# A change to a kernel

A Trainium2 kernel in Tile. Each change is traced through the code before it is run; then its result is given, and at the end why.

## The inputs

From the reference program:

~~~python
D_MODEL = 1024
BATCH = 1
SEQ = 512
DEPTH = 1
DEC_BATCH = 1
DEC_SEQ = 1024
PAST_LEN = 128
HEAD_DIM = 64
N_HEADS_DIL = 8
DIL_WIDTH = N_HEADS_DIL * HEAD_DIM
N_HEADS_GLA = 4
GLA_DK = 64
GLA_DV = 128
GLA_KEY_WIDTH = N_HEADS_GLA * GLA_DK
GLA_WIDTH = N_HEADS_GLA * GLA_DV
GLA_RANK = 16
GLA_TAU = 16.0
GLA_CHUNK = 64
DILATED_PATTERNS = ((128, 1), (512, 4), (2048, 16))
ROT_DIM = HEAD_DIM // 4
ROPE_THETA = 500000.0
D_FF = ((8 * D_MODEL // 3 + 255) // 256) * 256
EPS = 1e-6
NEG_INF = -1e30
PROJ_SPLITS = (DIL_WIDTH, DIL_WIDTH, DIL_WIDTH, GLA_KEY_WIDTH, GLA_KEY_WIDTH, GLA_WIDTH, GLA_WIDTH, 2 * GLA_RANK)
PROJ_WIDTH = sum(PROJ_SPLITS)
PROJ_OFFSETS = tuple(int(o) for o in np.cumsum(PROJ_SPLITS)[:-1])
kernel_name = "hybrid_gla_dilated_encoder"
_drawn_inputs = setup_inputs
def setup_inputs(seed: int = 0) -> dict:
    key = jax.random.key(seed)
    ks = jax.random.split(key, 16)
    f32 = jnp.float32
    nrm = lambda k, shape, scale: jax.random.normal(k, shape, f32) * scale
    gain = lambda k, n: jnp.ones((DEPTH, n), f32) + nrm(k, (DEPTH, n), 0.02)
    return {
        "x_prompt": nrm(ks[0], (BATCH, SEQ, D_MODEL), 1.0),
        "x_sample": nrm(ks[1], (DEC_BATCH, DEC_SEQ, D_MODEL), 1.0),
        "g_mix": gain(ks[2], D_MODEL),
        "w_in": nrm(ks[3], (DEPTH, D_MODEL, PROJ_WIDTH), D_MODEL ** -0.5),
        "w_gate_f": nrm(ks[4], (DEPTH, GLA_RANK, GLA_KEY_WIDTH), GLA_RANK ** -0.5),
        "b_gate_f": nrm(ks[5], (DEPTH, GLA_KEY_WIDTH), 0.1),
        "w_gate_b": nrm(ks[6], (DEPTH, GLA_RANK, GLA_KEY_WIDTH), GLA_RANK ** -0.5),
        "b_gate_b": nrm(ks[7], (DEPTH, GLA_KEY_WIDTH), 0.1),
        "g_gla": gain(ks[8], GLA_DV),
        "w_out": nrm(ks[9], (DEPTH, D_MODEL, D_MODEL), D_MODEL ** -0.5),
        "g_ffn": gain(ks[10], D_MODEL),
        "w_ffn_gate": nrm(ks[11], (DEPTH, D_MODEL, D_FF), D_MODEL ** -0.5),
        "w_ffn_up": nrm(ks[12], (DEPTH, D_MODEL, D_FF), D_MODEL ** -0.5),
        "w_ffn_down": nrm(ks[13], (DEPTH, D_FF, D_MODEL), D_FF ** -0.5),
        "g_final": jnp.ones((D_MODEL,), f32) + nrm(ks[14], (D_MODEL,), 0.02),
    }
def setup_inputs(seed=0):
    import zlib
    import numpy as np
    out = dict(_drawn_inputs(seed))
    spreads = {}
    factors = {'g_mix': 3.054,
     'b_gate_f': 3.951,
     'b_gate_b': 4.172,
     'g_gla': 6.339,
     'g_ffn': 4.206,
     'g_final': 2.873}
    for name, (base, spread) in spreads.items():
        noise = np.random.default_rng([zlib.crc32(name.encode()), seed]).standard_normal(out[name].shape)
        drawn = base * np.exp(spread * noise) if base else spread * noise
        out[name] = __import__('jax').numpy.asarray(drawn.astype(out[name].dtype))
    for name, factor in factors.items():
        out[name] = (out[name] * factor).astype(out[name].dtype)
    return out
~~~

## The kernel

This version passes the check below.

~~~python
from contextlib import ExitStack
from collections import deque
import numpy as np
import concourse.bass as bass
from concourse import mybir
from concourse.masks import make_identity
F32 = mybir.dt.float32
R32 = mybir.dt.float32r
I32 = mybir.dt.int32
AF = mybir.ActivationFunctionType
ALU = mybir.AluOpType
D = 1024
EPS = 1e-6
SEQS = [(0, 1024), (1024, 512)]
PSUM = bass.MemoryType.PSUM
def f32(ap):
    return ap.bitcast(F32)
def pa_phase(tc, x, w_in, g_mix, w_z, b_z, g_gla, c_bias, c_rope, c_tri, c_msk, catT, bcs, ident):
    nc = tc.nc
    st = ExitStack()
    E = st.enter_context
    sr = ExitStack()
    ER = sr.enter_context
    cst = E(tc.tile_pool(name="pa_c", bufs=1))
    hp = ER(tc.tile_pool(name="pa_h", bufs=8, side="right"))
    wp = ER(tc.tile_pool(name="pa_w", bufs=11, side="right"))
    rp = E(tc.tile_pool(name="pa_raw", bufs=3))
    dp = ER(tc.tile_pool(name="pa_d", bufs=1, side="right"))
    gp = E(tc.tile_pool(name="pa_g", bufs=1))
    tp = E(tc.tile_pool(name="pa_t", bufs=2))
    sp = E(tc.tile_pool(name="pa_s", bufs=3))
    pp = E(tc.tile_pool(name="pa_p", bufs=2))
    sm = E(tc.tile_pool(name="pa_sm", bufs=4))
    pj = E(tc.tile_pool(name="ps_pj", bufs=2, space=PSUM))
    psc = E(tc.tile_pool(name="ps_sc", bufs=2, space=PSUM))
    ptr = E(tc.tile_pool(name="ps_tr", bufs=2, space=PSUM))
    pv_ = E(tc.tile_pool(name="ps_pv", bufs=1, space=PSUM))
    pgl = E(tc.tile_pool(name="ps_gl", bufs=1, space=PSUM))
    V, A, G, PE = nc.vector, nc.scalar, nc.gpsimd, nc.tensor
    mh = cst.tile([128, 1], F32, name="mh")
    one = cst.tile([128, 1], F32, name="one")
    gm = cst.tile([128, 8], F32, name="gm")
    gg = cst.tile([128, 1], F32, name="gg")
    bias = cst.tile([128, 1920], F32, name="bias")
    rope = cst.tile([128, 8, 32], F32, name="rope")
    msk = cst.tile([128, 128], I32, name="msk")
    tri = cst.tile([128, 258], R32, name="tri")
    bz = cst.tile([128, 512], F32, name="bz")
    wz = cst.tile([128, 512], R32, name="wz")
    rstd = cst.tile([128, 12], F32, name="rstd")
    rstd8 = cst.tile([128, 12], F32, name="rstd8")
    V.memset(mh, -0.5)
    V.memset(one, 1.0)
    A.preload_act_table_set("natural_log_exp_and_others")
    def load_consts():
        nc.sync.dma_start(gg, g_gla)
        nc.sync.dma_start(rope, c_rope)
        nc.sync.dma_start(msk, c_msk)
        r = rp.tile([128, 512], F32, tag="raw", name="triraw")
        nc.sync.dma_start(r[:, :258], c_tri)
        A.copy(tri, r[:, :258])
        nc.sync.dma_start(bz, b_z.partition_broadcast(128))
        r = rp.tile([128, 512], F32, tag="raw", name="wzraw")
        V.memset(r, 0.0)
        for i in range(4):
            for d in range(2):
                dst = r[32 * i + 16 * d:32 * i + 16 * d + 16].rearrange("p (h d c) -> p h d c", d=2, c=64)
                nc.sync.dma_start(dst[:, :, d], w_z[d].rearrange("p (h c) -> p h c", c=64))
        A.copy(wz, r)
        V.tensor_tensor(wz[64:128], r[64:128], f32(wz)[64:128], op=ALU.subtract)
        nc.sync.dma_start(bias, c_bias)
    now = [0]
    tasks = {}
    def later(n, fn):
        tasks.setdefault(now[0] + n, []).append(fn)
    hh, hl, xin = {}, {}, {}
    def x_load(s, t):
        T = SEQS[s][0] // 128 + t
        xr = sp.tile([128, D], F32, tag="sc", name="xr")
        nc.sync.dma_start(xr, x[T * 128:(T + 1) * 128, :])
        xin[s, t] = xr
    def x_prep(s, t):
        T = SEQS[s][0] // 128 + t
        xr = xin.pop((s, t))
        h = hp.tile([128, 8, 128], R32, tag="hh", name="hh")
        l = hp.tile([128, 8, 128], R32, tag="hl", name="hl")
        hh[s, t], hl[s, t] = h, l
        for j in range(2):
            p = psc.tile([128, 4, 128], F32, tag="sc", name="pxt")
            for k in range(4):
                PE.transpose(p[:, k, :], xr[:, (4 * j + k) * 128:(4 * j + k + 1) * 128], ident)
            js = slice(4 * j, 4 * j + 4)
            A.copy(h[:, js], p)
            V.tensor_tensor(l[:, js], p, f32(h[:, js]), op=ALU.subtract)
        ss = sm.tile([128, 1], F32, tag="ss", name="ss")
        A.activation(xr, xr, AF.Square, accum_out=ss)
        ms = sm.tile([128, 1], F32, tag="ms", name="ms")
        G.tensor_scalar(ms, ss, 1.0 / D, EPS, op0=ALU.mult, op1=ALU.add)
        G.tensor_tensor(rstd[:, T:T + 1], ms, mh, op=ALU.pow)
        G.tensor_scalar(rstd8[:, T:T + 1], rstd[:, T:T + 1], 0.125, 1.0, op0=ALU.mult, op1=ALU.mult)
    W = {}
    def load_w(s, g, k, r=None):
        n = 416 if g == 0 else 384
        if r is None:
            r = rp.tile([128, 512], F32, tag="raw", name="wraw")
        nc.sync.dma_start(r[:, :n], w_in[g][:, k, :])
        h = wp.tile([128, 416], R32, tag="wh", name="wh")
        l = wp.tile([128, 416], R32, tag="wl", name="wl")
        A.activation(h[:, :n], r[:, :n], AF.Copy, scale=gm[:, k:k + 1])
        V.scalar_tensor_tensor(l[:, :n], r[:, :n], gm[:, k:k + 1], f32(h)[:, :n], op0=ALU.mult, op1=ALU.subtract)
        W[s, g, k] = (h, l)
    hs = {}
    def gates(s, t, ps):
        t0, S = SEQS[s]
        T = t0 // 128 + t
        g = tp.tile([128, 128], F32, tag="g32", bufs=1, name="g32")
        A.activation(g.rearrange("p (a b) -> p a b", a=4), ps[:, None, 384:416].to_broadcast([128, 4, 32]),
                     AF.Copy, scale=rstd[:, T:T + 1])
        bz_, bl_ = (pp, "pth"), (pp, "ptl")
        if s == 0 and t == 2:
            bz_, bl_ = (gp, "gqT"), (gp, "gat")
        if s == 0 and t == 3:
            bz_, bl_ = (gp, "gv"), (gp, "gr")
        def a():
            p = ptr.tile([128, 512], F32, tag="tr", name="ptr")
            PE.transpose(p[:, :128], g, ident)
            gs = tp.tile([128, 128], R32, tag="gs", bufs=1, name="gs")
            A.copy(gs, p[:, :128])
            for r in (32, 96):
                V.tensor_tensor(gs[r:r + 32], p[r:r + 32, :128], f32(gs)[r:r + 32], op=ALU.subtract)
            later(2, lambda: b(gs))
        def b(gs):
            zt = bz_[0].tile([128, 2, 512], F32, tag=bz_[1], name="zt")
            z, m = zt[:, 0], zt[:, 1]
            at = bl_[0].tile([128, 2, 512], R32, tag=bl_[1], name="lat")
            ah, al = at[:, 0], at[:, 1]
            p = ptr.tile([128, 512], F32, tag="tr", name="ptr")
            PE.matmul(p, lhsT=gs, rhs=wz, start=True, stop=True)
            V.tensor_tensor(z, p, bz, op=ALU.add)
            V.tensor_scalar(m, z, 0.0, None, op0=ALU.min)
            V.scalar_tensor_tensor(z, m, 2.0, z, op0=ALU.mult, op1=ALU.subtract)
            A.activation(z, z, AF.Exp)
            A.activation(z, z, AF.Ln, bias=one)
            G.tensor_tensor(z, m, z, op=ALU.subtract)
            A.copy(ah, z)
            G.tensor_tensor(al, z, f32(ah), op=ALU.subtract)
            later(9 if s == 0 and t < 4 else 6, lambda: c(m, ah, al))
        def c(m, ah, al):
            p = ptr.tile([128, 512], F32, tag="tr", name="ptr")
            for d in range(2):
                v4 = lambda q: q.rearrange("p (h d c) -> p h d c", d=2, c=64)[:, :, d]
                PE.matmul(v4(p), lhsT=tri[:, 128 * d:128 * d + 128], rhs=v4(ah), start=True, stop=False)
                PE.matmul(v4(p), lhsT=tri[:, 128 * d:128 * d + 128], rhs=v4(al), start=False, stop=True)
            A.copy(m, p)
            nc.sync.dma_start(bcs[t0 + t * 128:t0 + t * 128 + 128, :], m)
            p = ptr.tile([128, 512], F32, tag="tr", name="ptr")
            for i, q in enumerate((ah, al)):
                PE.matmul(p[0:2], lhsT=tri[:, 256:258], rhs=q, start=(i == 0), stop=(i == 1))
            hr = rp.tile([128, 512], F32, tag="raw", name="hr")[0:2]
            V.tensor_copy(hr, p[0:2])
            nc.sync.dma_start(hs[s][2 * t:2 * t + 2], hr)
            if t == S // 128 - 1:
                later(4, lambda: rhos(s))
        later(1, a)
    rho = {}
    def rhos(s):
        n = SEQS[s][1] // 128
        r = gp.tile([128, 4, 16], F32, tag="rho", name="rho")
        p = ptr.tile([128, 512], F32, tag="tr", name="ptr")
        for h in range(4):
            PE.transpose(p[:, 16 * h:16 * h + 2 * n], hs[s][0:2 * n, 128 * h:128 * h + 128], ident[0:2 * n, 0:2 * n])
        p3 = p[:, 0:64].rearrange("p (h c) -> p h c", h=4)
        V.tensor_copy(r[:, :, :2 * n], p3[:, :, :2 * n])
        r4 = r.rearrange("p h (t c) -> p h t c", c=2)
        V.tensor_tensor(r4[:, :, :n - 1, 0], r4[:, :, :n - 1, 1], r4[:, :, 1:n, 0], op=ALU.add)
        A.activation(r4[:, :, :n - 1, 0], r4[:, :, :n - 1, 0], AF.Exp)
        rho[s] = r4[:, :, :, 0]
    dil = {}
    def d_new(s, g):
        qk = dp.tile([128, 4, 1024], R32, tag="qk", name="qk")
        kl = dp.tile([128, 2, 1024], R32, tag="kl", name="kl")
        v = dp.tile([128, 8, 2, 128], R32, tag="v", name="v")
        dil[s, g] = (qk, kl, v)
    def d_evac(s, g, t, ps):
        T = SEQS[s][0] // 128 + t
        qk, kl, v = dil[s, g]
        a = tp.tile([128, 4, 2, 64], F32, tag="qk32", name="qk32")
        A.activation(a, ps[:, :256].rearrange("p (a d) -> p a d", d=64)[:, :, None, :].to_broadcast([128, 4, 2, 64]),
                     AF.Copy, scale=rstd[:, T:T + 1])
        a = a.rearrange("p a b d -> p (a b) d")
        pv3 = ps[:, 256:384].rearrange("p (h d) -> p h d", d=64)
        A.activation(v[:, t, :, 0:64], pv3, AF.Copy, scale=rstd[:, T:T + 1])
        V.scalar_tensor_tensor(v[:, t, :, 64:128], pv3, rstd[:, T:T + 1], f32(v[:, t, :, 0:64]),
                               op0=ALU.mult, op1=ALU.subtract)
        x16 = a[:, :, 0:16]
        w = tp.tile([128, 8, 16], F32, tag="rw", bufs=1, name="rw")
        cs = rope[:, t, :]
        R = G if s == 0 and g == 0 else V
        R.tensor_tensor(w[:, :, 0:8], a[:, :, 8:16], cs[:, None, 16:24].to_broadcast([128, 8, 8]), op=ALU.mult)
        R.tensor_tensor(w[:, :, 8:16], a[:, :, 0:8], cs[:, None, 24:32].to_broadcast([128, 8, 8]), op=ALU.mult)
        R.tensor_tensor(x16, x16, cs[:, None, 0:16].to_broadcast([128, 8, 16]), op=ALU.mult)
        R.tensor_tensor(x16, x16, w, op=ALU.add)
        def tr():
            p = ptr.tile([128, 4, 128], F32, tag="tr", name="ptr")
            for i in range(4):
                PE.transpose(p[:, i, :], a[:, 2 * i:2 * i + 2, :].rearrange("p a b -> p (a b)"), ident)
            sl = slice(t * 128, t * 128 + 128)
            A.copy(qk[:, :, sl], p)
            V.tensor_tensor(kl[:, :, sl], p[:, 2:4], f32(qk[:, 2:4, sl]), op=ALU.subtract)
            V.tensor_tensor(qk[64:128, 0:2, sl], p[64:128, 0:2], f32(qk[64:128, 0:2, sl]), op=ALU.subtract)
        later(4, tr)
    def attend(s, g):
        t0, S = SEQS[s]
        n = S // 128
        qk, kl, v = dil[s, g]
        units = [(h, t) for h in range(2) for t in range(n)]
        N = len(units)
        scs, pt = {}, {}
        def sc_(j):
            h, t = units[j]
            qs = qk[:, h, t * 128:t * 128 + 128]
            sc = sp.tile([128, 1024], F32, tag="sc", name="sc")
            mx = sm.tile([128, 2], F32, tag="mx", name="mx")
            for c in range(S // 512):
                p = psc.tile([128, 512], F32, tag="sc", name="psc")
                cs = slice(512 * c, 512 * c + 512)
                PE.matmul(p, lhsT=qs, rhs=qk[:, 2 + h, cs], start=True, stop=False)
                PE.matmul(p, lhsT=qs, rhs=kl[:, h, cs], start=False, stop=True)
                o = 896 - 128 * t + 512 * c
                V.tensor_tensor_reduce(sc[:, cs], p, bias[:, o:o + 512], scale=1.0, scalar=-3e38,
                                       op0=ALU.add, op1=ALU.max, accum_out=mx[:, c:c + 1])
            nm = sm.tile([128, 1], F32, tag="nm", name="nm")
            if S > 512:
                V.tensor_scalar(nm, mx[:, 0:1], mx[:, 1:2], -0.125, op0=ALU.max, op1=ALU.mult)
            else:
                V.tensor_scalar(nm, mx[:, 0:1], -0.125, None, op0=ALU.mult)
            l = sm.tile([128, 1], F32, tag="l", name="l")
            A.activation(sc[:, :S], sc[:, :S], AF.Exp, bias=nm, scale=0.125, accum_out=l)
            rl = sm.tile([128, 1], F32, tag="rl", name="rl")
            V.reciprocal(rl, l)
            G.tensor_scalar(sc[:, :S], sc[:, :S], rl, 1.0, op0=ALU.mult, op1=ALU.mult)
            scs[j] = sc
        def tr_(j):
            sc = scs.pop(j)
            i = j % 2
            if i == 0:
                for jj in range(n // 4):
                    pt[j // 2, jj] = (pp.tile([128, 4, 256], R32, tag="pth", name="pth"),
                                      pp.tile([128, 4, 256], R32, tag="ptl", name="ptl"))
            for jj in range(n // 4):
                p = ptr.tile([128, 4, 128], F32, tag="tr", name="ptr")
                for k in range(4):
                    PE.transpose(p[:, k, :], sc[:, (4 * jj + k) * 128:(4 * jj + k) * 128 + 128], ident)
                a, b = pt[j // 2, jj]
                a = a[:, :, i * 128:i * 128 + 128]
                A.copy(a, p)
                V.tensor_tensor(b[:, :, i * 128:i * 128 + 128], p, f32(a), op=ALU.subtract)
        def pv(m):
            h, t = units[2 * m]
            head = 2 * (g // 2) + h
            p = pv_.tile([128, 256], F32, tag="pv", name="pv")
            for k in range(n):
                a, b = pt[m, k // 4]
                PE.matmul(p, lhsT=v[:, k, h, :], rhs=a[:, k % 4, :], start=(k == 0), stop=False)
                PE.matmul(p, lhsT=v[:, k, h, :], rhs=b[:, k % 4, :], start=False, stop=(k == n - 1))
            o = tp.tile([64, 256], F32, tag="oT", name="oT")
            A.copy(o, p[64:128])
            V.tensor_tensor(o, p[0:64], o, op=ALU.add)
            nc.sync.dma_start(catT[64 * head:64 * head + 64, t0 + 128 * t:t0 + 128 * t + 256], o)
        for j in range(N + 3):
            if j < N:
                sc_(j)
            if j >= 4 and j % 2 == 0:
                pv((j - 4) // 2)
            if 2 <= j < N + 2:
                tr_(j - 2)
            yield
    gl = {}
    def g_new(s, g):
        d = {}
        for nm in ("qT", "at", "v", "r", "S"):
            d[nm] = gp.tile([128, 8, 128], F32, tag="g" + nm, name="g" + nm)
        gl[s, g] = d
    e_t = {}
    def g_gate(s, g, t):
        t0 = SEQS[s][0]
        hd = g // 2
        e = tp.tile([128, 2, 2, 64], F32, tag="e", name="e")
        nc.sync.dma_start(e[:, 1], bcs[t0 + t * 128:t0 + t * 128 + 128, hd * 128:hd * 128 + 128]
                          .rearrange("t (d c) -> t d c", d=2))
        A.activation(e[:, 0], e[:, 1], AF.Exp)
        A.activation(e[:, 1], e[:, 1], AF.Exp, scale=-1.0)
        e_t[s, g, t] = e
    def g_evac(s, g, t, ps):
        t0, S = SEQS[s]
        T = t0 // 128 + t
        n = S // 128
        hd = g // 2
        d = gl[s, g]
        e = e_t.pop((s, g, t))
        qi = tp.tile([128, 2, 64], F32, tag="qi", name="qi")
        ki = tp.tile([128, 2, 64], F32, tag="ki", name="ki")
        V.scalar_tensor_tensor(qi, ps[:, None, 0:64].to_broadcast([128, 2, 64]), rstd8[:, T:T + 1], e[:, 0],
                               op0=ALU.mult, op1=ALU.mult)
        V.scalar_tensor_tensor(ki, ps[:, None, 64:128].to_broadcast([128, 2, 64]), rstd[:, T:T + 1], e[:, 1],
                               op0=ALU.mult, op1=ALU.mult)
        A.activation(d["v"][:, t], ps[:, 128:256], AF.Copy, scale=rstd[:, T:T + 1])
        A.activation(d["r"][:, t], ps[:, 256:384], AF.Copy, scale=rstd[:, T:T + 1])
        kT = tp.tile([128, 128], F32, tag="kT", name="kT")
        qT = d["qT"][:, t]
        def tr():
            p = ptr.tile([128, 512], F32, tag="tr", name="ptr")
            PE.transpose(p[:, 0:128], qi.rearrange("p a b -> p (a b)"), ident)
            PE.transpose(p[:, 128:256], ki.rearrange("p a b -> p (a b)"), ident)
            A.copy(qT, p[:, 0:128])
            V.tensor_copy(kT, p[:, 128:256])
            later(2, att)
        def att():
            p = pgl.tile([128, 512], F32, tag="gl", name="pgl")
            pb = ptr.tile([128, 512], F32, tag="tr", name="ptr")
            PE.matmul(p[:, 128:256], lhsT=ki.rearrange("p a b -> p (a b)"), rhs=d["v"][:, t], start=True, stop=True)
            PE.matmul(p[:, 0:128], lhsT=kT[0:64], rhs=qT[0:64], start=True, stop=True)
            PE.matmul(pb[:, 0:128], lhsT=kT[64:128], rhs=qT[64:128], start=True, stop=True)
            at = d["at"][:, t]
            Sx = d["S"]
            u = gp.tile([128, 8, 128], F32, tag="gu", name="gu") if t == 0 else d["u"]
            d["u"] = u
            r = rho.get(s)
            A.copy(u[64:128, t], p[64:128, 128:256])
            if t == 0:
                A.copy(u[0:64, 0], p[0:64, 128:256])
            else:
                V.scalar_tensor_tensor(u[0:64, t], u[0:64, t - 1], r[0:64, hd, t - 1:t], p[0:64, 128:256],
                                       op0=ALU.mult, op1=ALU.add)
                G.tensor_scalar(Sx[0:64, t], u[0:64, t - 1], r[0:64, hd, t - 1:t], 1.0, op0=ALU.mult, op1=ALU.mult)
            A.copy(at, p[:, 0:128])
            V.copy_predicated(at, msk, pb[:, 0:128])
        later(4, tr)
    def g_scan(s, g):
        n = SEQS[s][1] // 128
        hd = g // 2
        d = gl[s, g]
        u, Sx = d["u"], d["S"]
        r = rho[s]
        for t in range(n - 2, -1, -1):
            G.tensor_scalar(Sx[64:128, t], u[64:128, t + 1], r[64:128, hd, t:t + 1], 1.0, op0=ALU.mult, op1=ALU.mult)
            if t > 0:
                G.tensor_tensor(u[64:128, t], u[64:128, t], Sx[64:128, t], op=ALU.add)
    def g_silu(s, g, c):
        rr = gl[s, g]["r"][:, 4 * c:4 * c + 4].rearrange("p a b -> p (a b)")
        zt = pp.tile([128, 2, 512], F32, tag="pth", name="zt")
        z, m = zt[:, 0], zt[:, 1]
        V.tensor_scalar(m, rr, 0.0, None, op0=ALU.min)
        V.scalar_tensor_tensor(z, m, 2.0, rr, op0=ALU.mult, op1=ALU.subtract)
        A.activation(z, z, AF.Exp)
        A.activation(z, z, AF.Ln, bias=one)
        V.tensor_tensor(z, m, z, op=ALU.subtract)
        A.activation(z, z, AF.Exp)
        G.tensor_tensor(rr, rr, z, op=ALU.mult)
    def g_out(s, g, t):
        t0, S = SEQS[s]
        n = S // 128
        hd = g // 2
        d = gl[s, g]
        p = psc.tile([128, 512], F32, tag="sc", name="pgo")
        PE.matmul(p[:, 0:128], lhsT=d["at"][:, t], rhs=d["v"][:, t], start=True, stop=False)
        r0 = 64 if t == 0 else 0
        r1 = 64 if t == n - 1 else 128
        PE.matmul(p[:, 0:128], lhsT=d["qT"][r0:r1, t], rhs=d["S"][r0:r1, t], start=False, stop=True)
        sq = tp.tile([128, 128], F32, tag="gsq", bufs=3, name="gsq")
        ss = sm.tile([128, 1], F32, tag="ss", name="ss")
        A.activation(sq, p[:, 0:128], AF.Square, accum_out=ss)
        ms = sm.tile([128, 1], F32, tag="ms", name="ms")
        rs = sm.tile([128, 1], F32, tag="rs", name="rs")
        G.tensor_scalar(ms, ss, 1.0 / 128, EPS, op0=ALU.mult, op1=ALU.add)
        G.tensor_tensor(rs, ms, mh, op=ALU.pow)
        V.scalar_tensor_tensor(sq, p[:, 0:128], rs, d["r"][:, t], op0=ALU.mult, op1=ALU.mult)
        def tr():
            p = ptr.tile([128, 512], F32, tag="tr", name="ptr")
            PE.transpose(p[:, 0:128], sq, ident)
            o = tp.tile([128, 128], F32, tag="goT", name="goT")
            A.activation(o, p[:, 0:128], AF.Copy, scale=gg)
            nc.sync.dma_start(catT[512 + 128 * hd:512 + 128 * hd + 128, t0 + 128 * t:t0 + 128 * t + 128], o)
        later(2, tr)
    att = [None, 0.0, 0.0]
    def att_steps():
        if att[0] is None:
            return
        att[2] += att[1]
        while att[2] >= 1.0 and att[0] is not None:
            att[2] -= 1.0
            if next(att[0], "end") == "end":
                att[0] = None
    def att_drain():
        while att[0] is not None:
            if next(att[0], "end") == "end":
                att[0] = None
    def tick():
        for fn in tasks.pop(now[0], ()):
            fn()
        att_steps()
        now[0] += 1
    steps = [(s, g) for s in range(2) for g in range(8)]
    x_load(0, 0)
    nc.sync.dma_start(gm, g_mix)
    x_prep(0, 0)
    big = [pp.tile([128, 2, 512], F32, tag="pth", name="wraw2") for _ in range(2)]
    raws = [None, None, big[0][:, 0], big[0][:, 1], big[1][:, 0], big[1][:, 1], None, None]
    for k in range(8):
        load_w(0, 0, k, raws[k])
    x_load(0, 1)
    x_load(0, 2)
    load_consts()
    for si, (s, g) in enumerate(steps):
        t0, S = SEQS[s]
        n = S // 128
        cols = 416 if g == 0 else 384
        nxt = steps[si + 1] if si + 1 < len(steps) else None
        if g == 0:
            hs[s] = gp.tile([16, 512], F32, tag="hs", name="hs")
        if g % 2 == 0:
            d_new(s, g)
        else:
            g_new(s, g)
            g_gate(s, g, 0)
            N = 2 * n + 3
            q = 4 * n
            def start(s=s, g=g, N=N, q=q):
                att[0], att[1], att[2] = attend(s, g - 1), N / (q - 7.0), 0.0
            later(6, start)
        if g % 2 == 0 and si > 0:
            ps_, pg = steps[si - 1]
            m = SEQS[ps_][1] // 128
            later(7, lambda ps_=ps_, pg=pg: g_scan(ps_, pg))
            for c in range(m // 4 - 1, -1, -1):
                later(4, lambda ps_=ps_, pg=pg, c=c: g_silu(ps_, pg, c))
            sp_ = 3 if n == 8 and m == 8 else 2 if m == 4 else 1
            for i in range(m):
                later((10 if m == 8 else 9) + sp_ * i, lambda ps_=ps_, pg=pg, t=m - 1 - i: g_out(ps_, pg, t))
        def mm(ps, t, k):
            wh, wl = W[s, g, k]
            a, b = hh[s, t], hl[s, t]
            for i, (l_, r_) in enumerate(((a, wh), (a, wl), (b, wh))):
                PE.matmul(ps[:, :cols], lhsT=l_[:, k, :], rhs=r_[:, :cols],
                          start=(k == 0 and i == 0), stop=(k == 7 and i == 2))
        for t in range(n):
            ps = pj.tile([128, 512], F32, tag="pj", name="pj")
            if s == 0 and g == 0:
                if t + 3 < n:
                    x_load(0, t + 3)
            for qd in range(4):
                for k in (2 * qd, 2 * qd + 1):
                    mm(ps, t, k)
                if s == 0 and g == 0 and qd == 3 and t + 1 < n:
                    x_prep(0, t + 1)
                if qd == 3:
                    if g % 2 == 0:
                        if t == 0:
                            att_drain()
                        if g == 0:
                            gates(s, t, ps)
                        d_evac(s, g, t, ps)
                    else:
                        g_evac(s, g, t, ps)
                        if t + 1 < n:
                            g_gate(s, g, t + 1)
                tick()
                if nxt:
                    j = 4 * (t - (n - 2)) + qd
                    if t == n - 2 and qd >= 1:
                        load_w(*nxt, qd - 1)
                    elif t == n - 1 and qd >= 1:
                        load_w(*nxt, qd + 2)
            if s == 0 and g == 7:
                if 3 <= t < 7:
                    x_load(1, t - 3)
                if t >= 4:
                    x_prep(1, t - 4)
        if nxt:
            for k in (6, 7):
                load_w(*nxt, k)
    att_drain()
    sr.close()
    yield pj
    s, g = steps[-1]
    while tasks:
        tick()
        yield
    g_scan(s, g)
    g_silu(s, g, 0)
    yield
    yield
    for t in range(3, -1, -1):
        g_out(s, g, t)
        tick()
        yield
        tick()
        yield
    while tasks:
        tick()
        yield
    st.close()
NF = 22
NT = 12
def of_phase(tc, x, catT, w_out, g_ffn, wg, wu, wd, g_fin, y, ident, before):
    nc = tc.nc
    V, A, G, PE = nc.vector, nc.scalar, nc.gpsimd, nc.tensor
    pj = next(before)
    sx = ExitStack()
    so = ExitStack()
    xr_p = sx.enter_context(tc.tile_pool(name="of_xr", bufs=1, side="right", reuse_waits="tile"))
    ct = so.enter_context(tc.tile_pool(name="of_ct", bufs=2, side="right", reuse_waits="tile"))
    wo = so.enter_context(tc.tile_pool(name="of_wo", bufs=1, side="right", reuse_waits="tile"))
    sw = ExitStack()
    wr = sw.enter_context(tc.tile_pool(name="of_wr", bufs=5, side="right", reuse_waits="tile"))
    x2 = [xr_p.tile([128, D], F32, name=f"x2_{i}") for i in range(2)]
    woh, cat = {}, {}
    def load_wo(k):
        raw = wr.tile([128, D], F32, tag="wraw", name="wraw")
        nc.sync.dma_start(raw, w_out[k])
        h = wo.tile([128, D], R32, name=f"woh{k}")
        l = wo.tile([128, D], R32, name=f"wol{k}")
        A.copy(h, raw)
        V.tensor_tensor(l, raw, f32(h), op=ALU.subtract)
        woh[k] = (h, l)
    def load_cat(t):
        raw = ct.tile([128, 8, 128], F32, tag="craw", bufs=1, name="craw")
        nc.sync.dma_start(raw, catT.rearrange("(k p) t -> p k t", p=128)[:, :, t * 128:(t + 1) * 128])
        h = ct.tile([128, 8, 128], R32, tag="ch", name="ch")
        l = ct.tile([128, 8, 128], R32, tag="cl", name="cl")
        A.copy(h, raw)
        V.tensor_tensor(l, raw, f32(h), op=ALU.subtract)
        cat[t] = (h, l)
    def o_mm(t, ps, k0, k1):
        h, l = cat[t]
        for k in range(k0, k1):
            wh, wl = woh[k]
            for i, (a, b) in enumerate(((h, wh), (h, wl), (l, wh))):
                for j in range(2):
                    PE.matmul(ps[j], lhsT=a[:, k, :], rhs=b[:, j * 512:(j + 1) * 512],
                              start=(k == 0 and i == 0), stop=(k == 7 and i == 2))
        if k1 == 8:
            for j in range(2):
                xs = x2[t][:, j * 512:(j + 1) * 512]
                V.tensor_tensor(xs, ps[j], xs, op=ALU.add)
    load_wo(0)
    load_cat(0)
    for k in range(1, 8):
        load_wo(k)
    sw.close()
    load_cat(1)
    for t in range(2):
        nc.sync.dma_start(x2[t], x[t * 128:(t + 1) * 128, :])
    work = [(t, k) for t in range(2) for k in range(8)]
    ps = None
    nb = 0
    for _ in before:
        nb += 1
        if nb > 3 and work:
            t, k = work.pop(0)
            if k == 0:
                ps = [pj.tile([128, 512], F32, tag="pj", name="pso") for _ in range(2)]
            o_mm(t, ps, k, k + 1)
    st = ExitStack()
    E = st.enter_context
    og = E(tc.tile_pool(name="of_g", bufs=2, reuse_waits="tile"))
    small = E(tc.tile_pool(name="of_small", bufs=4, reuse_waits="tile"))
    hpl = E(tc.tile_pool(name="of_h", bufs=1, reuse_waits="tile"))
    psA = E(tc.tile_pool(name="psA", bufs=4, space=PSUM, reuse_waits="tile"))
    psB = E(tc.tile_pool(name="psB", bufs=4, space=PSUM, reuse_waits="tile"))
    mh = small.tile([128, 1], F32, name="mh2", bufs=1)
    V.memset(mh, -0.5)
    x2 += [hpl.tile([128, D], F32, name=f"x2_{i}") for i in range(2, NT)]
    hh = [hpl.tile([128, 8, 512], R32, name=f"hh{i}") for i in range(2)]
    hl = [hpl.tile([128, 8, 512], R32, name=f"hl{i}") for i in range(2)]
    gB = og.tile([128, D], F32, tag="g", bufs=1, name="gB")
    for t in range(2, 4):
        nc.sync.dma_start(x2[t], x[t * 128:(t + 1) * 128, :])
    nc.sync.dma_start(gB, g_ffn.partition_broadcast(128))
    def rms(t, gain, out):
        ss = small.tile([128, 1], F32, tag="ss", name="ss")
        A.activation(out, x2[t], AF.Square, accum_out=ss)
        ms = small.tile([128, 1], F32, tag="ms", name="ms")
        G.tensor_scalar(ms, ss, 1.0 / D, EPS, op0=ALU.mult, op1=ALU.add)
        r = small.tile([128, 1], F32, tag="rs", name="rs")
        G.tensor_tensor(r, ms, mh, op=ALU.pow)
        V.scalar_tensor_tensor(out, x2[t], r, gain, op0=ALU.mult, op1=ALU.mult)
    h2 = {}
    def o_norm(t):
        h2[t] = og.tile([128, D], F32, tag="h2", bufs=3, name="h2")
        rms(t, gB, h2[t])
    def o_tr(t, j):
        s = h2[t]
        b, o = divmod(t, 4)
        ps = psB.tile([128, 4, 128], F32, tag="b", name="pst")
        for k in range(4):
            PE.transpose(ps[:, k, :], s[:, (4 * j + k) * 128:(4 * j + k + 1) * 128], ident)
        dh = hh[b][:, 4 * j:4 * j + 4, o * 128:(o + 1) * 128]
        dl = hl[b][:, 4 * j:4 * j + 4, o * 128:(o + 1) * 128]
        A.copy(dh, ps)
        V.tensor_tensor(dl, ps, f32(dh), op=ALU.subtract)
    for t, k in work:
        if k == 0:
            ps = [pj.tile([128, 512], F32, tag="pj", name="pso") for _ in range(2)]
        o_mm(t, ps, k, k + 1)
    for t in range(2):
        o_norm(t)
    for t in range(2, NT):
        if t == 2:
            load_cat(2)
        if t + 1 < NT:
            load_cat(t + 1)
        if t + 2 < NT:
            nc.sync.dma_start(x2[t + 2], x[(t + 2) * 128:(t + 3) * 128, :])
        ps = [psA.tile([128, 512], F32, tag="a", name="pso") for _ in range(2)]
        o_mm(t, ps, 0, 8)
        if t < 8:
            o_norm(t)
        if t - 2 < 8:
            o_tr(t - 2, 0)
            o_tr(t - 2, 1)
    so.close()
    sf = ExitStack()
    wp = sf.enter_context(tc.tile_pool(name="fw", bufs=3, side="right", reuse_waits="tile"))
    dp = sf.enter_context(tc.tile_pool(name="fd", bufs=3, side="right", reuse_waits="tile"))
    ap_ = sf.enter_context(tc.tile_pool(name="fa", bufs=2, side="right", reuse_waits="tile"))
    h3 = sf.enter_context(tc.tile_pool(name="of_h3", bufs=1, side="right", reuse_waits="tile"))
    hh.append(h3.tile([128, 8, 512], R32, name="hh2"))
    hl.append(h3.tile([128, 8, 512], R32, name="hl2"))
    W = {}
    def load_gu(f, which):
        raw = wp.tile([128, 8, 128], F32, tag="raw", name="raw")
        nc.sync.dma_start(raw, (wg if which == 0 else wu)[f])
        h = wp.tile([128, 8, 128], R32, tag="gh", name="gh")
        l = wp.tile([128, 8, 128], R32, tag="gl", name="gl")
        A.copy(h, raw)
        G.tensor_tensor(l, raw, f32(h), op=ALU.subtract)
        W[f, which] = (h, l)
    def load_d(f):
        raw = wp.tile([128, D], F32, tag="raw", name="raw")
        nc.sync.dma_start(raw, wd[f])
        r = []
        for j in range(2):
            h = dp.tile([128, 512], R32, tag="dh", name="dh")
            l = dp.tile([128, 512], R32, tag="dl", name="dl")
            rr = raw[:, j * 512:(j + 1) * 512]
            A.copy(h, rr)
            G.tensor_tensor(l, rr, f32(h), op=ALU.subtract)
            r.append((h, l))
        W[f, 2] = r
    act = {}
    def gu(f, tb, extra=()):
        pss = []
        ex = list(extra)
        for w in range(2):
            ps = psA.tile([128, 512], F32, tag="a", name="psg")
            wh, wl = W[f, w]
            for k in range(8):
                for i, (a, b) in enumerate(((wh, hh), (wh, hl), (wl, hh))):
                    PE.matmul(ps, lhsT=a[:, k, :], rhs=b[tb][:, k, :], start=(k == 0 and i == 0),
                              stop=(k == 7 and i == 2))
                if k in (3, 7) and ex:
                    ex.pop(0)()
            pss.append(ps)
        s = ap_.tile([128, 512], F32, tag="s", name="s")
        A.activation(s, pss[0], AF.Silu)
        V.tensor_tensor(s, pss[1], s, op=ALU.mult)
        h = ap_.tile([128, 512], R32, tag="ah", name="ah")
        l = ap_.tile([128, 512], R32, tag="al", name="al")
        A.copy(h, s)
        V.tensor_tensor(l, s, f32(h), op=ALU.subtract)
        act[f, tb] = (h, l)
    def dn(f, tb):
        h, l = act.pop((f, tb))
        for o in range(4):
            for j in range(2):
                dh, dl = W[f, 2][j]
                ps = psB.tile([128, 512], F32, tag="b", name="psd")
                sl = slice(o * 128, (o + 1) * 128)
                PE.matmul(ps, lhsT=h[:, sl], rhs=dh, start=True, stop=False)
                PE.matmul(ps, lhsT=h[:, sl], rhs=dl, start=False, stop=False)
                PE.matmul(ps, lhsT=l[:, sl], rhs=dh, start=False, stop=True)
                xs = x2[tb * 4 + o][:, j * 512:(j + 1) * 512]
                V.tensor_tensor(xs, ps, xs, op=ALU.add)
            if f == NF - 1:
                t = tb * 4 + o
                out = og.tile([128, D], F32, tag="h2", bufs=3, name="yo")
                rms(t, gF, out)
                nc.sync.dma_start(y[t * 128:(t + 1) * 128, :], out)
    load_gu(0, 0)
    load_gu(0, 1)
    prev = None
    for f in range(NF):
        for tb in range(3):
            if f == 0 and tb < 2:
                ts = range(8 + 2 * tb, 10 + 2 * tb)
                for t in ts:
                    o_norm(t)
                gu(f, tb, [lambda t=t, j=j: o_tr(t, j) for t in ts for j in range(2)])
            elif f == 0 and tb == 2:
                gu(f, tb)
                gF = og.tile([128, D], F32, tag="g", bufs=1, name="gF")
                nc.sync.dma_start(gF, g_fin.partition_broadcast(128))
            else:
                gu(f, tb)
            if tb == 0:
                load_d(f)
            if prev:
                dn(*prev)
            prev = (f, tb)
            if f + 1 < NF and tb >= 1:
                load_gu(f + 1, tb - 1)
    dn(*prev)
    sf.close()
    st.close()
    sx.close()
def consts():
    f=np.float32
    d=np.arange(1920)[None,:]-896-np.arange(128)[:,None]
    ad=abs(d)
    m=(ad<=64).astype(int)+((d%4==0)&(ad<=256))+((d%16==0)&(ad<=1024))
    bias=np.where(m>0,8*np.log(np.maximum(m,1)),-1e30).astype(f)
    inv=(np.float64(500000.0)**(-np.arange(0,16,2)/16.0)).astype(f)
    ang=np.arange(1024,dtype=f)[:,None]*inv[None,:]
    c=np.cos(ang.astype(np.float64)); s=np.sin(ang.astype(np.float64))
    rope=np.concatenate([c,c,-s,s],1).astype(f).reshape(8,128,32).transpose(1,0,2)
    i=np.arange(128)
    tf=((i[:,None]<=i[None,:]).astype(f)-(i[:,None]<=63).astype(f))/16
    tb=((i[:,None]>=i[None,:]).astype(f)-(i[:,None]>=64).astype(f))/16
    hi=np.stack([(i<64),(i>=64)],1).astype(f)/16
    tri=np.concatenate([tf,tb,hi],1).astype(f)
    msk=(i[:,None]>i[None,:]).astype(np.int32)
    return bias,np.ascontiguousarray(rope),tri,msk
def layout_win(w):
    w=w.reshape(8,128,3104).transpose(1,0,2)
    q,k,v=w[...,0:512],w[...,512:1024],w[...,1024:1536]
    qa,ka=w[...,1536:1792],w[...,1792:2048]
    va,ra,gl=w[...,2048:2560],w[...,2560:3072],w[...,3072:3104]
    out=[]
    for i in range(4):
        a=slice(128*i,128*i+128); b=slice(64*i,64*i+64)
        p=[q[...,a],k[...,a],v[...,a]]
        if i==0: p.append(gl)
        out.append(np.ascontiguousarray(np.concatenate(p,-1)))
        out.append(np.ascontiguousarray(np.concatenate([qa[...,b],ka[...,b],va[...,a],ra[...,a]],-1)))
    return out
def encoder_layer(tc, a, y):
    with tc.tile_pool(name="ident", bufs=1) as c:
        ident = c.tile([128, 128], F32, name="ident")
        make_identity(tc.nc, ident)
        catT = tc.dram_tile([1024, 1536], F32, name="catT")
        bcs = tc.dram_tile([1536, 512], F32, name="bcs")
        with tc.manual_schedule(engines={mybir.EngineType.PE}):
            pa = pa_phase(tc, a["x"], [a[f"w_in{i}"] for i in range(8)], a["g_mix"], a["w_z"], a["b_z"],
                          a["g_gla"], a["c_bias"], a["c_rope"], a["c_tri"], a["c_msk"], catT, bcs, ident)
            of_phase(tc, a["x"], catT, a["w_out"], a["g_ffn"], a["w_gate"], a["w_up"], a["w_down"],
                     a["g_final"], y, ident, pa)
def layout(i):
    x = np.concatenate([i["x_sample"][0], i["x_prompt"][0]], 0)
    bias, rope, tri, msk = consts()
    a = {
        "x": x,
        "g_mix": i["g_mix"][0].reshape(8, 128).T,
        "w_z": np.stack([i["w_gate_f"][0], i["w_gate_b"][0]]),
        "b_z": np.stack([i["b_gate_f"][0].reshape(4, 64), i["b_gate_b"][0].reshape(4, 64)], 1).reshape(512),
        "g_gla": i["g_gla"][0].reshape(128, 1),
        "w_out": i["w_out"][0].reshape(8, 128, 1024),
        "g_ffn": i["g_ffn"][0],
        "w_gate": i["w_ffn_gate"][0].reshape(8, 128, 22, 128).transpose(2, 1, 0, 3),
        "w_up": i["w_ffn_up"][0].reshape(8, 128, 22, 128).transpose(2, 1, 0, 3),
        "w_down": i["w_ffn_down"][0].reshape(22, 128, 1024),
        "g_final": i["g_final"],
        "c_bias": bias, "c_rope": rope, "c_tri": tri, "c_msk": msk,
    }
    for j, w in enumerate(layout_win(i["w_in"][0])):
        a[f"w_in{j}"] = w
    return {k: np.ascontiguousarray(v) for k, v in a.items()}
def kernel(**inputs):
    import concourse.bacc as _bacc
    import concourse.tile as _tile
    from concourse.bass_utils import run_bass_kernel_spmd as _run
    arrays = layout({k: np.asarray(v) for k, v in inputs.items()})
    nc = _bacc.Bacc("TRN2", target_bir_lowering=False, num_devices=1, dynamic_dma_scratch_size=1024)
    args = {
        k: nc.dram_tensor(f"in_{k}", v.shape, mybir.dt.from_np(v.dtype), kind="ExternalInput").ap()
        for k, v in arrays.items()
    }
    y = nc.dram_tensor("out_y", (1536, 1024), F32, kind="ExternalOutput").ap()
    with _tile.TileContext(nc) as tc:
        encoder_layer(tc, args, y)
    r = _run(nc, [{f"in_{k}": v for k, v in arrays.items()}], core_ids=[0])
    out = r.results[0]["out_y"]
    return out[1024:].reshape(1, 512, 1024), out[:1024].reshape(1, 1024, 1024)
~~~

## The check

Each version is built for the chip and then run in the instruction-level simulator with its race detector on. The run must end, and the outputs must be finite and agree with the reference within bounds. A version can fail by a data race, a semaphore race, a deadlock, NaN or inf, wrong values, a read of memory that it has not written, or a refusal by the build. The simulator fills memory that was never written with NaN and refuses most reads of bytes that still belong to an earlier tile. Tile gives a tile its slot at its first write; tiles of one tag take their slots in the order in which the code first writes them, while other ready work may be reordered; a deadlock over slots is found when the kernel is built.

## Change 1, to the kernel above

~~~diff
--- before.py
+++ after.py
@@ -15,6 +15,8 @@
 PSUM = bass.MemoryType.PSUM
 def f32(ap):
     return ap.bitcast(F32)
+K = dict(a0=2, a=2, b0=2, b=2, c0=9, c=7, rho=4, tr0=5, tr=4, gtr=4, att0=4, att=2, as0=7, as1=6, sub=7.0,
+         sub1=7.0, scan=7, silu=4, silud=0, go8=10, go4=9, sp88=3, spm4=2, sp48=1, gotr=2, xq0=3, xq=1, xt=0, x1l=3, x1p=4, x1q=3, dt=2, dpv=4, w0=1, ropeG=0)
 def pa_phase(tc, x, w_in, g_mix, w_z, b_z, g_gla, c_bias, c_rope, c_tri, c_msk, catT, bcs, ident):
     nc = tc.nc
     st = ExitStack()
@@ -128,7 +130,7 @@
             A.copy(gs, p[:, :128])
             for r in (32, 96):
                 V.tensor_tensor(gs[r:r + 32], p[r:r + 32, :128], f32(gs)[r:r + 32], op=ALU.subtract)
-            later(2, lambda: b(gs))
+            later(K["b0"] if s == 0 else K["b"], lambda: b(gs))
         def b(gs):
             zt = bz_[0].tile([128, 2, 512], F32, tag=bz_[1], name="zt")
             z, m = zt[:, 0], zt[:, 1]
@@ -144,7 +146,7 @@
             G.tensor_tensor(z, m, z, op=ALU.subtract)
             A.copy(ah, z)
             G.tensor_tensor(al, z, f32(ah), op=ALU.subtract)
-            later(9 if s == 0 and t < 4 else 6, lambda: c(m, ah, al))
+            later(K["c0"] if s == 0 and t < 4 else K["c"], lambda: c(m, ah, al))
         def c(m, ah, al):
             p = ptr.tile([128, 512], F32, tag="tr", name="ptr")
             for d in range(2):
@@ -160,8 +162,8 @@
             V.tensor_copy(hr, p[0:2])
             nc.sync.dma_start(hs[s][2 * t:2 * t + 2], hr)
             if t == S // 128 - 1:
-                later(4, lambda: rhos(s))
-        later(1, a)
+                later(K["rho"], lambda: rhos(s))
+        later(K["a0"] if s == 0 else K["a"], a)
     rho = {}
     def rhos(s):
         n = SEQS[s][1] // 128
@@ -195,7 +197,7 @@
         x16 = a[:, :, 0:16]
         w = tp.tile([128, 8, 16], F32, tag="rw", bufs=1, name="rw")
         cs = rope[:, t, :]
-        R = G if s == 0 and g == 0 else V
+        R = G if (s == 0 or K["ropeG"]) and g == 0 else V
         R.tensor_tensor(w[:, :, 0:8], a[:, :, 8:16], cs[:, None, 16:24].to_broadcast([128, 8, 8]), op=ALU.mult)
         R.tensor_tensor(w[:, :, 8:16], a[:, :, 0:8], cs[:, None, 24:32].to_broadcast([128, 8, 8]), op=ALU.mult)
         R.tensor_tensor(x16, x16, cs[:, None, 0:16].to_broadcast([128, 8, 16]), op=ALU.mult)
@@ -208,7 +210,7 @@
             A.copy(qk[:, :, sl], p)
             V.tensor_tensor(kl[:, :, sl], p[:, 2:4], f32(qk[:, 2:4, sl]), op=ALU.subtract)
             V.tensor_tensor(qk[64:128, 0:2, sl], p[64:128, 0:2], f32(qk[64:128, 0:2, sl]), op=ALU.subtract)
-        later(4, tr)
+        later(K["tr0"] if g == 0 else K["tr"], tr)
     def attend(s, g):
         t0, S = SEQS[s]
         n = S // 128
@@ -267,13 +269,13 @@
             A.copy(o, p[64:128])
             V.tensor_tensor(o, p[0:64], o, op=ALU.add)
             nc.sync.dma_start(catT[64 * head:64 * head + 64, t0 + 128 * t:t0 + 128 * t + 256], o)
-        for j in range(N + 3):
+        for j in range(N - 1 + K["dpv"]):
             if j < N:
                 sc_(j)
-            if j >= 4 and j % 2 == 0:
-                pv((j - 4) // 2)
-            if 2 <= j < N + 2:
-                tr_(j - 2)
+            if j >= K["dpv"] and (j - K["dpv"]) % 2 == 0:
+                pv((j - K["dpv"]) // 2)
+            if K["dt"] <= j < N + K["dt"]:
+                tr_(j - K["dt"])
             yield
     gl = {}
     def g_new(s, g):
@@ -314,7 +316,7 @@
             PE.transpose(p[:, 128:256], ki.rearrange("p a b -> p (a b)"), ident)
             A.copy(qT, p[:, 0:128])
             V.tensor_copy(kT, p[:, 128:256])
-            later(2, att)
+            later(K["att0"] if g == 1 and t < min(4, n - 1) else K["att"], att)
         def att():
             p = pgl.tile([128, 512], F32, tag="gl", name="pgl")
             pb = ptr.tile([128, 512], F32, tag="tr", name="ptr")
@@ -335,7 +337,7 @@
                 G.tensor_scalar(Sx[0:64, t], u[0:64, t - 1], r[0:64, hd, t - 1:t], 1.0, op0=ALU.mult, op1=ALU.mult)
             A.copy(at, p[:, 0:128])
             V.copy_predicated(at, msk, pb[:, 0:128])
-        later(4, tr)
+        later(K["gtr"], tr)
     def g_scan(s, g):
         n = SEQS[s][1] // 128
         hd = g // 2
@@ -381,7 +383,7 @@
             o = tp.tile([128, 128], F32, tag="goT", name="goT")
             A.activation(o, p[:, 0:128], AF.Copy, scale=gg)
             nc.sync.dma_start(catT[512 + 128 * hd:512 + 128 * hd + 128, t0 + 128 * t:t0 + 128 * t + 128], o)
-        later(2, tr)
+        later(K["gotr"], tr)
     att = [None, 0.0, 0.0]
     def att_steps():
         if att[0] is None:
@@ -423,20 +425,20 @@
         else:
             g_new(s, g)
             g_gate(s, g, 0)
-            N = 2 * n + 3
+            N = 2 * n - 1 + K["dpv"]
             q = 4 * n
             def start(s=s, g=g, N=N, q=q):
-                att[0], att[1], att[2] = attend(s, g - 1), N / (q - 7.0), 0.0
-            later(6, start)
+                att[0], att[1], att[2] = attend(s, g - 1), N / (q - K["sub" if s == 0 else "sub1"]), 0.0
+            later(K["as0"] if s == 0 and g == 1 else K["as1"], start)
         if g % 2 == 0 and si > 0:
             ps_, pg = steps[si - 1]
             m = SEQS[ps_][1] // 128
-            later(7, lambda ps_=ps_, pg=pg: g_scan(ps_, pg))
+            later(K["scan"], lambda ps_=ps_, pg=pg: g_scan(ps_, pg))
             for c in range(m // 4 - 1, -1, -1):
-                later(4, lambda ps_=ps_, pg=pg, c=c: g_silu(ps_, pg, c))
-            sp_ = 3 if n == 8 and m == 8 else 2 if m == 4 else 1
+                later(K["silu"] + K["silud"] * (m // 4 - 1 - c), lambda ps_=ps_, pg=pg, c=c: g_silu(ps_, pg, c))
+            sp_ = K["sp88"] if n == 8 and m == 8 else K["spm4"] if m == 4 else K["sp48"]
             for i in range(m):
-                later((10 if m == 8 else 9) + sp_ * i, lambda ps_=ps_, pg=pg, t=m - 1 - i: g_out(ps_, pg, t))
+                later((K["go8"] if m == 8 else K["go4"]) + sp_ * i, lambda ps_=ps_, pg=pg, t=m - 1 - i: g_out(ps_, pg, t))
         def mm(ps, t, k):
             wh, wl = W[s, g, k]
             a, b = hh[s, t], hl[s, t]
@@ -451,7 +453,7 @@
             for qd in range(4):
                 for k in (2 * qd, 2 * qd + 1):
                     mm(ps, t, k)
-                if s == 0 and g == 0 and qd == 3 and t + 1 < n:
+                if s == 0 and g == 0 and qd == (K["xq0"] if t == 0 else K["xq"]) and t + 1 < n:
                     x_prep(0, t + 1)
                 if qd == 3:
                     if g % 2 == 0:
@@ -464,6 +466,11 @@
                         g_evac(s, g, t, ps)
                         if t + 1 < n:
                             g_gate(s, g, t + 1)
+                if s == 0 and g == 7:
+                    if K["x1l"] <= t < K["x1l"] + 4 and qd == K["x1q"]:
+                        x_load(1, t - K["x1l"])
+                    if K["x1p"] <= t < K["x1p"] + 4 and qd == K["x1q"]:
+                        x_prep(1, t - K["x1p"])
                 tick()
                 if nxt:
                     j = 4 * (t - (n - 2)) + qd
@@ -471,11 +478,6 @@
                         load_w(*nxt, qd - 1)
                     elif t == n - 1 and qd >= 1:
                         load_w(*nxt, qd + 2)
-            if s == 0 and g == 7:
-                if 3 <= t < 7:
-                    x_load(1, t - 3)
-                if t >= 4:
-                    x_prep(1, t - 4)
         if nxt:
             for k in (6, 7):
                 load_w(*nxt, k)
~~~

### Trace

**Step 1. The hunks.**
- `K`: a table of delays.
- `a`→`b`: stays 2.
- `b`→`c`: stays 9 for s=0, t<4, otherwise 6→7. Touches `zt`/`lat` (tags `pth`, `ptl`), `bcs`, `hs`, `hr`.
- `rhos` delay stays 4. `gates`→`a` goes 1→2 (`g32`, bufs=1).
- `R`: `ropeG=0`, unchanged.
- `d_evac`→`tr`: 4→5 for g=0 (`qk32`, bufs=2; `qk`, `kl`).
- `attend` loop: `dpv=4`, `dt=2`, identical.
- GLA `tr`→`att`: 2→4 for g=1, t<min(4,n-1) (`ki`, `kT`, bufs=2; `rho`, `gu`).
- `gtr=4`, `gotr=2`: unchanged.
- `start`: 6→7 for s=0, g=1. N and rate unchanged.
- Scan, silu and out delays: unchanged.
- `x_prep(0,t+1)` moves from qd=3 to qd=1 for t≥1 (`pxt`, `hh`, `hl`, `rstd`).
- `x_load(1,·)` and `x_prep(1,·)` move from after the qd=3 tick to before it.

**Step 2. The clock.** Tick 4t+qd, counted from g=0 of each sequence. For s=0, g=1 starts at 32. For s=1, g=1 starts at 16. Code at (t,qd) ahead of `tick()` is emitted before that tick's tasks. Tasks run in registration order, then `att_steps`. PE order is the emission order (`manual_schedule`).

**Step 3. Gate chain, s=0.** `gates` runs at 4t+3, `a` at 4t+5, `b` at 4t+7. `c` runs at 16, 20, 24, 28 for t<4, and at 4t+14 = 30, 34, 38, 42 for t≥4. `rhos(0)` runs at 46.
- `g32`: written at 4t+3, read by `a` at 4t+5, rewritten at 4t+7. One slot suffices.
- `pth`/`ptl`, two slots: b(0)=7, b(1)=11, b(4)=23 after c(0)=16, b(5)=27 after c(1)=20, b(6)=31 after c(4)=30, b(7)=35 after c(5)=34. Each release is emitted earlier.
- t=2, 3 borrow `gqT`, `gat`, `gv`, `gr`, released at c(2)=24 and c(3)=28. The g=1 tiles are first written from 35.

**Step 4. Is `bcs` written before `g_gate` reads it, s=0?** `g_gate(0,1,0)` comes at the start of 32, and c(0)=16. `g_gate(t+1)` comes at 35+4t. Row 5 is read at 51 with c(5)=34, and row 7 at 59 with c(7)=42. Every write is earlier.

**Step 5. The same for s=1.** c(t)=4t+14: 14, 18, 22, 26. The reads are row 0 at the start of 16, row 1 at 19, row 2 at 23 and row 3 at 27. The margin is one tick, on the right side.
- `pth`: `g_silu(0,7,c)` takes two `zt` at tick 4 with no PE use.
- b(0)=7, b(1)=11, b(2)=15 after c(0)=14, b(3)=19 after c(1)=18.
- The earlier attention was drained at tick 3.

**Step 6. Is `rho` present for `att`, s=0?** `r = rho.get(s)` is used for t≥1. `g_evac` runs at 35+4t and `tr` at 39+4t. `att` runs at 43+4t for t<4: att(0)=43, att(1)=47. `rhos(0)`=46 precedes 47. For t≥4, att(4)=57 follows att(3)=55, so `u[0:64,t-1]` is written first.

**Step 7. The same for s=1.** `rhos` = 26+4 = 30. `g_evac` runs at 19+4t and `tr` at 23+4t. att(0)=27, att(1)=31, att(2)=35, att(3)=35+2=37. 30 precedes 31, and `g_scan` at 32+7=39 follows 37.
- `rhos(1)` rewrites tag `rho` after the last s=0 reader, `g_scan(0,7)` at 7.
- `hs[1]` is first written at 14, long after `rhos(0)`.

**Step 8. Does the longer `att` delay exhaust `ki` (two slots)?** `ki(t)` is written at 35+4t and last read by the matmul in att(t) at 43+4t. `ki(t+2)` is written in `g_evac` at 43+4t, emitted before that tick's tasks. So its write waits on a release by a PE instruction emitted later. A cycle needs a PE instruction ahead of att(t) that waits on something held by `ki(t+2)`.
- Tick 43 (t=0): `tr(1)` was registered at 39 in `g_evac`, before att(0), so PE runs tr(1) then att(0). tr(1) needs `qi(1)`, `ki(1)` and a `ptr` slot.
- att(0) needs `ki(0)`, `v`, `kT(0)`, `qT(0)`, `pgl` and a `ptr` slot.
- `ptr` slots are released by copies on ScalarE and VectorE such as `V.tensor_copy(kT, p[:, 128:256])`. Only PE is under manual order, so these ready instructions may be placed ahead of the blocked `ki(2)` write.
- `kT(1)` takes the second `kT` slot. `kT(2)` at 47 follows att(0).
- `ki(2)` holds `pj(2)`, which is next needed by mm(t=4) at 48, after att(0).
- `g_gate(3)` needs the slot of `e(1)`, freed by `ki(1)`. `e(2)` is wanted for `e(4)` at 47.

No cycle forms. At 47 and 51 the pattern repeats. `ki(5)` at 55 waits on att(3) at 55, and `ki(6)` at 59 follows att(4)=57. For s=1, `ki(2)` at 27 waits on att(0)=27 and `ki(3)` at 31 on att(1)=31, in the same way.

**Step 9. `qk32` with delay 5.** a(t) is written at 4t+3 and read by `tr` at 4t+8. a(t+2) is written at 4t+11, so two slots suffice.

**Step 10. Is `qk` complete before `attend`, s=0?** tr(7) is at 36. `start` is at 39 with rate 19/25=0.76, so the first step is at 40. The order holds. The remaining steps are drained at g=2, t=0.
- `pth`: steps j=0 at 40, j=1 at 41, j=2 at 42 (sum 3.04). At 42, c(7) runs as a task before `att_steps`. `tr_(0)` needs two `pth` and two `ptl` slots, freed by c(6)=38 and c(7)=42, both emitted earlier. The count is tight but in order.

**Step 11. The same for s=1.** tr(3) is at 15+5=20. `start` is at 22 with rate 11/9=1.22: j=0 at 22, j=1 at 23, j=2 at 24, j=3 at 25, j=4 and j=5 at 26 (sum 6.11).
- `tr_(0)` at 24 needs one `pth` slot, freed by c(2)=22.
- The second pair is taken in `tr_(2)` at j=4, tick 26. c(3)=26 is a task and comes first, and `pv(0)` precedes it as well.

**Step 12. `x_prep(0,t+1)` at 4t+1.**
- `xin[0,t+1]` exists: t=1 needs x(2), loaded at the start, and later ones come from `x_load(0,t+3)`.
- With three `sc` slots, x(t+3) at 4t reuses the slot of x(t), prepared at 4(t-1)+1, or at 3 for t=1.
- `rstd[:,t+1]` is written before its read at 4t+7.
- `psc` has no other user in s=0, g=0.

**Step 13. `x_prep(1,·)` before the tick.**
- x(1,t-3) is loaded at t=3..6 and prepared at t=4..7, load preceding prep by one tile.
- `hh(1,t-4)` reuses the slot of `hh(0,t-4)`, whose last matmuls were emitted at tile t-4.
- `xr` shares `sc` with the running attention, where two `sc` tiles are live between steps. At one tick x(k+1) is loaded before x(k) is prepared, which can make four tiles for three slots. The load then waits for x_prep(k)'s transposes and Square, which need only x(k). It is not consumed until four ticks later.
- `sc_(j)` needs a slot before `tr_(j-2)` on PE only for its VectorE evacuation. Its two score matmul groups take both `psc` slots, and `tr_(j-2)` follows them and frees an `sc` slot. Both `psc` slots are released by `pxt` copies and earlier evacuations that were emitted before.
- The exact slot hand-out by the scheduler is not in the printed lines.

**Step 14. Weighing.** Every moved read has its writer emitted earlier, and no operand or pool size changes. The riskiest new access is the write of `ki(t+2)` emitted ahead of `att(t)`. It is closed by `manual_schedule(engines={mybir.EngineType.PE})` fixing only PE, with no earlier PE instruction depending on it. The `sc` pressure in g=7 is the second risk. Both would show as a deadlock at build. A pass is expected.

Verdict before the run: it passes the check (chance of passing: 66 in 100).

### Result

The version passed the check.

## Why change 1 passed

A near version read memory that it had not written, or went out of bounds:

~~~text
RuntimeError: Attempt to read data for sbuf tensor gu_8181 (id: 1328) accessed memory that's potentially conflicting with
  - gu_6290 (line 326, 
~~~

From that version to this one (the hunks that bear on the fault; 11 others are left out):

~~~diff
--- before.py
+++ after.py
@@ -16,4 +16,6 @@
 def f32(ap):
     return ap.bitcast(F32)
+K = dict(a0=2, a=2, b0=2, b=2, c0=9, c=7, rho=4, tr0=5, tr=4, gtr=4, att0=4, att=2, as0=7, as1=6, sub=7.0,
+         sub1=7.0, scan=7, silu=4, silud=0, go8=10, go4=9, sp88=3, spm4=2, sp48=1, gotr=2, xq0=3, xq=1, xt=0, x1l=3, x1p=4, x1q=3, dt=2, dpv=4, w0=1, ropeG=0)
 def pa_phase(tc, x, w_in, g_mix, w_z, b_z, g_gla, c_bias, c_rope, c_tri, c_msk, catT, bcs, ident):
     nc = tc.nc
@@ -315,5 +317,5 @@
             A.copy(qT, p[:, 0:128])
             V.tensor_copy(kT, p[:, 128:256])
-            later(4 if g == 1 and t < 4 else 2, att)
+            later(K["att0"] if g == 1 and t < min(4, n - 1) else K["att"], att)
         def att():
             p = pgl.tile([128, 512], F32, tag="gl", name="pgl")
@@ -424,18 +426,18 @@
             g_new(s, g)
             g_gate(s, g, 0)
-            N = 2 * n + 3
+            N = 2 * n - 1 + K["dpv"]
             q = 4 * n
             def start(s=s, g=g, N=N, q=q):
-                att[0], att[1], att[2] = attend(s, g - 1), N / (q - 7.0), 0.0
-            later(7 if s == 0 and g == 1 else 6, start)
+                att[0], att[1], att[2] = attend(s, g - 1), N / (q - K["sub" if s == 0 else "sub1"]), 0.0
+            later(K["as0"] if s == 0 and g == 1 else K["as1"], start)
         if g % 2 == 0 and si > 0:
             ps_, pg = steps[si - 1]
             m = SEQS[ps_][1] // 128
-            later(7, lambda ps_=ps_, pg=pg: g_scan(ps_, pg))
+            later(K["scan"], lambda ps_=ps_, pg=pg: g_scan(ps_, pg))
             for c in range(m // 4 - 1, -1, -1):
-                later(4, lambda ps_=ps_, pg=pg, c=c: g_silu(ps_, pg, c))
-            sp_ = 3 if n == 8 and m == 8 else 2 if m == 4 else 1
+                later(K["silu"] + K["silud"] * (m // 4 - 1 - c), lambda ps_=ps_, pg=pg, c=c: g_silu(ps_, pg, c))
+            sp_ = K["sp88"] if n == 8 and m == 8 else K["spm4"] if m == 4 else K["sp48"]
             for i in range(m):
-                later((10 if m == 8 else 9) + sp_ * i, lambda ps_=ps_, pg=pg, t=m - 1 - i: g_out(ps_, pg, t))
+                later((K["go8"] if m == 8 else K["go4"]) + sp_ * i, lambda ps_=ps_, pg=pg, t=m - 1 - i: g_out(ps_, pg, t))
         def mm(ps, t, k):
             wh, wl = W[s, g, k]
~~~

The change retimes deferred work, and a read is right only if the code emits its writer first. The order of emission comes from the code: `tick` runs `tasks.pop(now[0], ())` in registration order.

The place that separates this version from the near one is `gu` for s=1, g=1 (n=4), with ticks counted from g=0 of s=1. `g_scan` is registered at tick 32 with `K["scan"]`=7 and runs at 39. Its first trip (t=2) reads `u[64:128, t + 1]`, block 3, which `A.copy(u[64:128, t], p[64:128, 128:256])` writes in att(3). For t=3, `g_evac` is at 31 and `tr` at 35. The test `t < min(4, n - 1)` is false for t=3, so the delay is 2 and att(3) runs at 37, before the scan.

The near version had `later(4 if g == 1 and t < 4 else 2, att)`, which puts att(3) at 39. It was registered at 35, after `g_scan`, so the scan was emitted first. It read block 3 of the new `gu` tile while that block of the single slot still held an earlier tile's bytes. This fits the message, a read of `gu_8181` in conflict with `gu_6290`. The message does not name the reader. By this count the only read of `gu` emitted ahead of its writer is the first GpSimd `tensor_scalar` in `g_scan`.

Behaviour on the chip: not run.

The trace in hindsight. Step 7 decided it: "att(3)=35+2=37" and "`g_scan` at 32+7=39 follows 37". It did not credit `min(4, n - 1)`, and step 14 ranked the `ki` and `sc` slots above this margin.

Step 10 is false in "The remaining steps are drained at g=2, t=0". At 19/25 per tick from tick 39, the sum reaches 19 at tick 63, so all 19 steps are emitted before the drain at 67. Step 5 is false in the same way in "The earlier attention was drained at tick 3": that attention starts at tick 6 of g=7 and emits its last step at tick 30 of that group, before s=1 begins.

Steps 8 and 13 rested on a guess about how Tile orders the non-PE engines and hands out slots. The pass settles that neither `ki` nor `sc` deadlocks at build.

To carry over. When a delay in a tick-scheduled emitter grows, recount the last tile of the shortest sequence against consumers registered at the start of the next phase. On a tie the task registered earlier is emitted first.
